# Expert loop: finer-grained hand-offs between the vector, scalar and tensor engines (gather, gate transpose, expert output copy)

A Trainium2 kernel in raw Bass, reviewed for correctness before it was run.

## The reference

~~~python
import math
import jax, jax.numpy as jnp
from jax import lax
import numpy as np
D_MODEL = 1024
BATCH = 1
SEQ = 512
DEPTH = 1
SSD_HEADDIM = 64
SSD_HEADS = 24
SSD_INNER = SSD_HEADS * SSD_HEADDIM
SSD_GROUPS = 4
SSD_STATE = 128
SSD_CONV = 5
SSD_CHUNK = 128
SSD_BC = 2 * SSD_GROUPS * SSD_STATE
XBC_DIM = SSD_INNER + SSD_BC
S5_GROUP = 16
S5_WIDTH = 768
S5_GROUPS = S5_WIDTH // S5_GROUP
S5_STATE = 64
N_BRANCHES = 2
IN_COLS = SSD_INNER + XBC_DIM + 2 * SSD_HEADS + S5_WIDTH + N_BRANCHES * D_MODEL
SPLITS = (SSD_INNER, SSD_INNER + XBC_DIM, SSD_INNER + XBC_DIM + 2 * SSD_HEADS,
          SSD_INNER + XBC_DIM + 2 * SSD_HEADS + S5_WIDTH)
N_EXPERTS = 16
EXPERT_FF = 2816
CAPACITY_FACTOR = 2
DEEPNORM_ALPHA = (2.0 * DEPTH) ** 0.25
DEEPNORM_BETA = (8.0 * DEPTH) ** -0.25
LN_EPS = 1e-5
RMS_EPS = 1e-5
F32 = jnp.float32
kernel_name = "hybrid_ssd_s5_ec_moe_deepnorm"
def _layer_norm(x, g, b):
    xf = x.astype(F32)
    mu = jnp.mean(xf, -1, keepdims=True)
    var = jnp.mean(jnp.square(xf - mu), -1, keepdims=True)
    return ((xf - mu) * lax.rsqrt(var + LN_EPS) * g.astype(F32) + b.astype(F32)).astype(x.dtype)
def _dwconv_centred(x, w, b):
    k = w.shape[0]
    y = lax.conv_general_dilated(x, w[:, None, :].astype(x.dtype), window_strides=(1,),
                                 padding=[(k // 2, k // 2)],
                                 dimension_numbers=('NWC', 'WIO', 'NWC'),
                                 feature_group_count=x.shape[-1])
    return y + b.astype(x.dtype)
def _ssd_scan(xh, dt, a, bm, cm):
    bsz, l, h, p = xh.shape
    g, n = bm.shape[-2:]
    hg = h // g
    q = SSD_CHUNK
    c = l // q
    xdt = (xh.astype(F32) * dt[..., None]).reshape(bsz, c, q, g, hg, p)
    bc = bm.astype(F32).reshape(bsz, c, q, g, n)
    cc = cm.astype(F32).reshape(bsz, c, q, g, n)
    cs = jnp.cumsum((dt * a).reshape(bsz, c, q, g, hg), axis=2)
    seg = cs[:, :, :, None] - cs[:, :, None, :]
    mask = jnp.tril(jnp.ones((q, q), bool))[None, None, :, :, None, None]
    decay = jnp.where(mask, jnp.exp(jnp.where(mask, seg, 0.0)), 0.0)
    cb = jnp.einsum('bcqgn,bcsgn->bcqsg', cc, bc)
    wts = cb[..., None] * decay
    y_diag = jnp.einsum('bcqsgh,bcsghp->bcqghp', wts, xdt)
    last = cs[:, :, -1:]
    xw = xdt * jnp.exp(last - cs)[..., None]
    states = jnp.einsum('bcsgn,bcsghp->bcghpn', bc, xw)
    chunk_decay = jnp.exp(last[:, :, 0])
    def step(carry, inp):
        st, dec = inp
        return carry * dec[..., None, None] + st, carry
    init = jnp.zeros((bsz, g, hg, p, n), F32)
    _, prev = lax.scan(step, init, (jnp.moveaxis(states, 1, 0), jnp.moveaxis(chunk_decay, 1, 0)))
    prev = jnp.moveaxis(prev, 0, 1)
    y_off = jnp.einsum('bcqgn,bcghpn->bcqghp', cc, prev) * jnp.exp(cs)[..., None]
    return (y_diag + y_off).reshape(bsz, l, h, p)
def _ssd_branch(z, xbc, dt_raw, conv_w, conv_b, a_log_f, a_log_b, dt_bias_f, dt_bias_b,
                d_skip, norm_g, w_out):
    bsz, l, _ = z.shape
    xbc = jax.nn.silu(_dwconv_centred(xbc, conv_w, conv_b))
    xs, bm, cm = jnp.split(xbc, [SSD_INNER, SSD_INNER + SSD_BC // 2], axis=-1)
    xh = xs.reshape(bsz, l, SSD_HEADS, SSD_HEADDIM)
    bm = bm.reshape(bsz, l, SSD_GROUPS, SSD_STATE)
    cm = cm.reshape(bsz, l, SSD_GROUPS, SSD_STATE)
    dt_f_raw, dt_b_raw = jnp.split(dt_raw.astype(F32), 2, axis=-1)
    dt_f = jax.nn.softplus(dt_f_raw + dt_bias_f.astype(F32))
    dt_b = jax.nn.softplus(dt_b_raw + dt_bias_b.astype(F32))
    a_f = -jnp.exp(a_log_f.astype(F32))
    a_b = -jnp.exp(a_log_b.astype(F32))
    flip = lambda t: jnp.flip(t, axis=1)
    y_f = _ssd_scan(xh, dt_f, a_f, bm, cm)
    y_b = flip(_ssd_scan(flip(xh), flip(dt_b), a_b, flip(bm), flip(cm)))
    y = y_f + y_b + xh.astype(F32) * d_skip.astype(F32)[:, None]
    y = y.reshape(bsz, l, SSD_INNER) * jax.nn.silu(z.astype(F32))
    y = y.reshape(bsz, l, SSD_GROUPS, SSD_INNER // SSD_GROUPS)
    y = y * lax.rsqrt(jnp.mean(y * y, -1, keepdims=True) + RMS_EPS)
    y = y.reshape(bsz, l, SSD_INNER) * norm_g.astype(F32)
    return y.astype(z.dtype) @ w_out
def _s5_direction(ug, a_re, a_im, log_step, b_re, b_im):
    lam = lax.complex(a_re.astype(F32), a_im.astype(F32))
    step = jnp.exp(log_step.astype(F32))[:, None]
    a_bar = jnp.exp(lam * step)
    b_bar = ((a_bar - 1.0) / lam)[..., None] * lax.complex(b_re.astype(F32), b_im.astype(F32))
    bu = jnp.einsum('blgk,gpk->blgp', ug.astype(F32).astype(jnp.complex64), b_bar)
    a_seq = jnp.broadcast_to(a_bar, (1, ug.shape[1]) + a_bar.shape)
    def combine(e1, e2):
        a1, b1 = e1
        a2, b2 = e2
        return a2 * a1, a2 * b1 + b2
    _, states = lax.associative_scan(combine, (a_seq, bu), axis=1)
    return states
def _s5_branch(u, a_re_f, a_im_f, log_step_f, a_re_b, a_im_b, log_step_b,
               b_re, b_im, c_re, c_im, d_skip, w_glu_a, w_glu_b):
    bsz, l, _ = u.shape
    ug = u.reshape(bsz, l, S5_GROUPS, S5_GROUP)
    s_f = _s5_direction(ug, a_re_f, a_im_f, log_step_f, b_re, b_im)
    s_b = jnp.flip(_s5_direction(jnp.flip(ug, 1), a_re_b, a_im_b, log_step_b, b_re, b_im), 1)
    c = lax.complex(c_re.astype(F32), c_im.astype(F32))
    y = jnp.real(jnp.einsum('blgp,gkp->blgk', s_f + s_b, c)).reshape(bsz, l, S5_WIDTH)
    y = y + u.astype(F32) * d_skip.astype(F32)
    y = jax.nn.gelu(y).astype(u.dtype)
    return (y @ w_glu_a) * jax.nn.sigmoid(y @ w_glu_b)
def _expert_choice_ffn(x, w_router, w_e1, w_e3, w_e2):
    bsz, n, d = x.shape
    cap = CAPACITY_FACTOR * n // N_EXPERTS
    aff = jax.nn.softmax((x @ w_router).astype(F32), axis=-1)
    gate, idx = lax.top_k(jnp.swapaxes(aff, 1, 2), cap)
    xin = jax.vmap(lambda xb, ib: xb[ib])(x, idx)
    hid = jax.nn.silu(jnp.einsum('becd,edf->becf', xin, w_e1)) * jnp.einsum('becd,edf->becf', xin, w_e3)
    y = jnp.einsum('becf,efd->becd', hid, w_e2) * gate[..., None].astype(x.dtype)
    flat_idx = (idx + (jnp.arange(bsz, dtype=idx.dtype) * n)[:, None, None]).reshape(-1)
    out = jax.ops.segment_sum(y.reshape(-1, d), flat_idx, num_segments=bsz * n)
    return out.reshape(bsz, n, d)
def _layer(h, w_in, conv_w, conv_b, ssd_a_log_f, ssd_a_log_b, ssd_dt_bias_f, ssd_dt_bias_b,
           ssd_d, ssd_norm_g, w_out_ssd, s5_a_re_f, s5_a_im_f, s5_log_step_f, s5_a_re_b,
           s5_a_im_b, s5_log_step_b, s5_b_re, s5_b_im, s5_c_re, s5_c_im, s5_d, w_glu_a, w_glu_b,
           w_o, ln1_g, ln1_b, w_router, w_e1, w_e3, w_e2, ln2_g, ln2_b):
    proj = h @ w_in
    z, xbc, dt_raw, u, gates = jnp.split(proj, SPLITS, axis=-1)
    y_a = _ssd_branch(z, xbc, dt_raw, conv_w, conv_b, ssd_a_log_f, ssd_a_log_b,
                      ssd_dt_bias_f, ssd_dt_bias_b, ssd_d, ssd_norm_g, w_out_ssd)
    y_b = _s5_branch(u, s5_a_re_f, s5_a_im_f, s5_log_step_f, s5_a_re_b, s5_a_im_b, s5_log_step_b,
                     s5_b_re, s5_b_im, s5_c_re, s5_c_im, s5_d, w_glu_a, w_glu_b)
    g_a, g_b = jnp.split(gates, 2, axis=-1)
    mix = jax.nn.sigmoid(g_a) * y_a + jax.nn.sigmoid(g_b) * y_b
    h = _layer_norm(DEEPNORM_ALPHA * h + mix @ w_o, ln1_g, ln1_b)
    h = _layer_norm(DEEPNORM_ALPHA * h + _expert_choice_ffn(h, w_router, w_e1, w_e3, w_e2), ln2_g, ln2_b)
    return h
def setup_inputs(seed: int = 0) -> dict:
    key = jax.random.key(seed)
    ks = iter(jax.random.split(key, 48))
    L_ = DEPTH
    def nrm(shape, scale):
        return jax.random.normal(next(ks), (L_,) + shape, F32) * scale
    def unif(shape, lo, hi):
        return jax.random.uniform(next(ks), (L_,) + shape, F32, lo, hi)
    def dt_bias():
        dt = jnp.exp(unif((SSD_HEADS,), math.log(1e-3), math.log(1e-1)))
        return dt + jnp.log(-jnp.expm1(-dt))
    a_im_base = jnp.pi * jnp.arange(S5_STATE, dtype=F32)
    inp = {}
    inp["x"] = jax.random.normal(next(ks), (BATCH, SEQ, D_MODEL), F32)
    inp["w_in"] = nrm((D_MODEL, IN_COLS), D_MODEL ** -0.5)
    inp["conv_w"] = nrm((SSD_CONV, XBC_DIM), SSD_CONV ** -0.5)
    inp["conv_b"] = nrm((XBC_DIM,), 0.01)
    inp["ssd_a_log_f"] = jnp.log(unif((SSD_HEADS,), 1.0, 16.0))
    inp["ssd_a_log_b"] = jnp.log(unif((SSD_HEADS,), 1.0, 16.0))
    inp["ssd_dt_bias_f"] = dt_bias()
    inp["ssd_dt_bias_b"] = dt_bias()
    inp["ssd_d"] = 1.0 + nrm((SSD_HEADS,), 0.1)
    inp["ssd_norm_g"] = 1.0 + nrm((SSD_INNER,), 0.02)
    inp["w_out_ssd"] = nrm((SSD_INNER, D_MODEL), SSD_INNER ** -0.5)
    inp["s5_a_re_f"] = -0.5 + nrm((S5_GROUPS, S5_STATE), 0.01)
    inp["s5_a_im_f"] = a_im_base + nrm((S5_GROUPS, S5_STATE), 0.01)
    inp["s5_log_step_f"] = unif((S5_GROUPS,), math.log(1e-3), math.log(1e-1))
    inp["s5_a_re_b"] = -0.5 + nrm((S5_GROUPS, S5_STATE), 0.01)
    inp["s5_a_im_b"] = a_im_base + nrm((S5_GROUPS, S5_STATE), 0.01)
    inp["s5_log_step_b"] = unif((S5_GROUPS,), math.log(1e-3), math.log(1e-1))
    inp["s5_b_re"] = nrm((S5_GROUPS, S5_STATE, S5_GROUP), (2 * S5_GROUP) ** -0.5)
    inp["s5_b_im"] = nrm((S5_GROUPS, S5_STATE, S5_GROUP), (2 * S5_GROUP) ** -0.5)
    inp["s5_c_re"] = nrm((S5_GROUPS, S5_GROUP, S5_STATE), S5_STATE ** -0.5)
    inp["s5_c_im"] = nrm((S5_GROUPS, S5_GROUP, S5_STATE), S5_STATE ** -0.5)
    inp["s5_d"] = nrm((S5_WIDTH,), 1.0)
    inp["w_glu_a"] = nrm((S5_WIDTH, D_MODEL), S5_WIDTH ** -0.5)
    inp["w_glu_b"] = nrm((S5_WIDTH, D_MODEL), S5_WIDTH ** -0.5)
    inp["w_o"] = nrm((D_MODEL, D_MODEL), DEEPNORM_BETA * D_MODEL ** -0.5)
    inp["ln1_g"] = 1.0 + nrm((D_MODEL,), 0.02)
    inp["ln1_b"] = nrm((D_MODEL,), 0.02)
    inp["w_router"] = nrm((D_MODEL, N_EXPERTS), D_MODEL ** -0.5)
    inp["w_e1"] = nrm((N_EXPERTS, D_MODEL, EXPERT_FF), D_MODEL ** -0.5)
    inp["w_e3"] = nrm((N_EXPERTS, D_MODEL, EXPERT_FF), D_MODEL ** -0.5)
    inp["w_e2"] = nrm((N_EXPERTS, EXPERT_FF, D_MODEL), DEEPNORM_BETA * EXPERT_FF ** -0.5)
    inp["ln2_g"] = 1.0 + nrm((D_MODEL,), 0.02)
    inp["ln2_b"] = nrm((D_MODEL,), 0.02)
    return inp
def reference(x, w_in, conv_w, conv_b, ssd_a_log_f, ssd_a_log_b, ssd_dt_bias_f, ssd_dt_bias_b,
              ssd_d, ssd_norm_g, w_out_ssd, s5_a_re_f, s5_a_im_f, s5_log_step_f, s5_a_re_b,
              s5_a_im_b, s5_log_step_b, s5_b_re, s5_b_im, s5_c_re, s5_c_im, s5_d, w_glu_a, w_glu_b,
              w_o, ln1_g, ln1_b, w_router, w_e1, w_e3, w_e2, ln2_g, ln2_b):
    h = x
    for i in range(DEPTH):
        h = _layer(h, w_in[i], conv_w[i], conv_b[i], ssd_a_log_f[i], ssd_a_log_b[i],
                   ssd_dt_bias_f[i], ssd_dt_bias_b[i], ssd_d[i], ssd_norm_g[i], w_out_ssd[i],
                   s5_a_re_f[i], s5_a_im_f[i], s5_log_step_f[i], s5_a_re_b[i], s5_a_im_b[i],
                   s5_log_step_b[i], s5_b_re[i], s5_b_im[i], s5_c_re[i], s5_c_im[i], s5_d[i],
                   w_glu_a[i], w_glu_b[i], w_o[i], ln1_g[i], ln1_b[i], w_router[i], w_e1[i],
                   w_e3[i], w_e2[i], ln2_g[i], ln2_b[i])
    return h
_drawn_inputs = setup_inputs
def setup_inputs(seed=0):
    import zlib
    import numpy as np
    out = dict(_drawn_inputs(seed))
    spreads = {}
    factors = {'conv_b': 8.0,
     'ssd_d': 3.826,
     'ssd_norm_g': 21.216,
     's5_a_re_f': 64.0,
     's5_a_im_f': 49.064,
     's5_log_step_f': 46.264,
     's5_a_re_b': 64.0,
     's5_a_im_b': 47.632,
     's5_log_step_b': 46.096,
     's5_b_re': 46.56,
     's5_b_im': 46.424,
     's5_c_re': 47.352,
     's5_c_im': 46.072,
     'ln1_b': 2.742,
     'ln2_g': 24.356,
     'ln2_b': 23.056,
     'w_glu_b': 18.232,
     's5_d': 2.925,
     'w_glu_a': 2.694}
    for name, (base, spread) in spreads.items():
        noise = np.random.default_rng([zlib.crc32(name.encode()), seed]).standard_normal(out[name].shape)
        drawn = base * np.exp(spread * noise) if base else spread * noise
        out[name] = __import__('jax').numpy.asarray(drawn.astype(out[name].dtype))
    for name, factor in factors.items():
        out[name] = (out[name] * factor).astype(out[name].dtype)
    return out
~~~

## The kernel before

This version passed the check below.

Parts that the change does not touch are left out, as marked.

~~~python
from contextlib import ExitStack
import numpy as np
import concourse.bass as bass
from concourse import mybir
F32 = mybir.dt.float32
ALU = mybir.AluOpType
ACT = mybir.ActivationFunctionType
AX = mybir.AxisListType
P = 128
D_MODEL, SEQ = 1024, 512
KT = D_MODEL // P
TT = SEQ // P
HEADS, HEADDIM, GROUPS = 24, 64, 4
HG = HEADS // GROUPS
GI = HG * HEADDIM
INNER = HEADS * HEADDIM
XBC = INNER + 2 * GROUPS * P
CONV = 5
S5_W, S5_K, S5_P = 768, 16, 64
S5_G = S5_W // S5_K
GP = S5_G // 2
T = 4
NC = SEQ // T
PARAMS = 22
QB = 4
NQ = GP // QB
COL_Z, COL_XBC = 0, INNER
COL_DT = COL_XBC + XBC
COL_U = COL_DT + 2 * HEADS
COL_GA = COL_U + S5_W
COL_GB = COL_GA + D_MODEL
EXPERTS, FF = 16, 2816
CAP = 2 * SEQ // EXPERTS
FC = 256
NCH = FF // FC
ALPHA = 2.0 ** 0.25
EPS = 1e-5
TWO_PI = 2 * np.pi
# ... lines 39 to 41 left out
ROUND = 12582912.0
PI_LIM = 3.1415925
# ... lines 44 to 84 left out
def encoder(nc, A, out):
    SL = weight_slices()
    FIRST_GATE = 3
    FIRST_XBC = FIRST_GATE + 4
    FIRST_Z = FIRST_XBC + XBC // 512
    GATES = 4 * TT
    EARLY = 4
    FIRST_MIX = FIRST_Z + GROUPS
    NW = 2
    w_dram = {"w_in": A["w_in"][0], "w_out": A["w_out_ssd"][0], "glu_a": A["w_glu_a"][0],
              "glu_b": A["w_glu_b"][0], "w_o": A["w_o"][0]}
    u_dram = nc.dram_tensor("u_scratch", (S5_W, T, NC), F32, kind="Internal").ap()
    y_dram = nc.dram_tensor("y_scratch", (S5_W, T, NC), F32, kind="Internal").ap()
    g_dram = nc.dram_tensor("gate_scratch", (4, P, TT, 512), F32, kind="Internal").ap()
    toep_dram = nc.dram_tensor("toeplitz_scratch", (S5_W, (2 * T - 1) * S5_K), F32, kind="Internal").ap()
    with ExitStack() as ctx:
        WORDS = 53200
        arena = ctx.enter_context(nc.sbuf_tensor("arena", [P, WORDS], F32))
        ps = ctx.enter_context(nc.psum_tensor("ps", [P, 8, 512], F32))
        def sem(name):
            return ctx.enter_context(nc.semaphore(name))
        C = Space(arena, 0, 2300)
# ... lines 107 to 118 left out
        R = Space(arena, C0, W0)
# ... lines 120 to 123 left out
        S = Space(arena, R.at, W0)
        x_nat = S.take(TT, D_MODEL)
        vbd = x_nat.rearrange("p a b -> p (a b)").rearrange("p (n g d r c) -> p n g d r c", n=2, g=QB, d=2, r=2)
        U = S.take(GP, NC)
        M = S.take(GP, P)
# ... lines 129 to 140 left out
        LEVELS = 7
# ... lines 142 to 145 left out
        E = Space(arena, S.at, W0)
# ... lines 147 to 151 left out
        X = S.take(2, 2, 2, QB, NC)
# ... lines 153 to 155 left out
        Z_AHEAD = 2
        S = Space(arena, yT_at, W0)
# ... lines 158 to 173 left out
        S = Space(arena, S.at, W0)
        dmat, uf, emat, gmat = S.take(HG, P), S.take(HG, P), S.take(HG, P), S.take(2, HG, P)
        S = Space(arena, S2.at - 4 * SEQ, W0)
        rhs_f, rhs_b = S.take(HG, P), S.take(HG, P)
        S = Space(arena, mix_at, W0)
# ... lines 179 to 181 left out
        RING = 12 * 2048
        S = Space(arena, max(S.at, C0 + RING), W0)
# ... lines 184 to 201 left out
        S = Space(arena, C0 + RING, mix_end)
# ... lines 203 to 229 left out
        def _(sp):
# ... lines 231 to 279 left out
            for q in range(NQ):
                toeplitz_blocks(q)
                if q >= 1:
                    y_to_dram(q - 1)
                while i < FIRST_XBC + 2 and EARLY + 2 * (q + 1) >= TT * (i - 1 - FIRST_GATE):
                    slices(i, i + 1)
                    i += 1
# ... lines 287 to 304 left out
            with sp.Fori(0, EXPERTS // 4) as it:
                for u in range(2):
                    for c in range(NCH):
                        i = NCH * u + c
                        for kind in range(6):
                            which, e = divmod(kind, 2)
                            w = w_e[which][bass.ds(4 * it + 2 * u + e, 1)].rearrange("a m n -> (a m) n")
                            if which < 2:
                                src = w.rearrange("(k p) f -> p k f", p=P)[:, :, FC * c:FC * c + FC]
                                dst = ring[:, kind, i % 2].rearrange("p (k f) -> p k f", k=KT)
                            else:
                                src = w[FC * c:FC * c + FC].rearrange("(j p) d -> p j d", p=P)
                                dst = ring[:, kind, i % 2].rearrange("p (j d) -> p j d", j=2)
                            sp.wait_ge(w_used[kind], 2 * NCH * it + i + 1)
                            sp.dma_start(dst, src).then_inc(w_loaded[kind][i % 2], 16)
            for c in range(TT):
# ... lines 321 to 323 left out
        def state_maps(eng, n, tmp, q):
# ... lines 325 to 328 left out
            for d in range(2):
                powers = pt[:, 1, :, 0, gs, 1:] if d == 0 else pt[:, 0, :, 1, gs, 0:T]
                b_re, b_im = (mid2(bbar[:, d, r, gs, :], T) for r in range(2))
                p_re, p_im = (last(powers[:, r], S5_K) for r in range(2))
# ... lines 333 to 338 left out
                if d == 0:
                    n.link(ins)
                else:
                    ins.then_inc(s.w_ready, 1)
                    eng.wait_ge(s.w_ready, q + 1)
                    n.wait()
        @block.gpsimd
        def _(pool):
            n = Steps(pool, s.pool_step)
            n.link(pool.memset(ones, 1.0))
            pool.memset(eps_col, EPS).then_inc(s.consts_ready, 1)
            for m, step, op in ((ident, 1, ALU.is_equal), (m_le, 1, ALU.is_ge), (m_gt, -1, ALU.is_gt), (m_ge, -1, ALU.is_ge), (m_lt, 1, ALU.is_gt)):
                pool.affine_select(out=m, in_=ones, pattern=[[step, P]], compare_op=op, fill=0.0, base=0,
                                   channel_multiplier=-step).then_inc(s.consts_ready, 1)
# ... lines 353 to 361 left out
            def tables(q, d):
# ... lines 363 to 368 left out
                for k in range(LEVELS):
# ... lines 370 to 377 left out
                    if k < LEVELS - 1:
                        n.link(ins)
                    else:
                        ins.then_inc(s.tab_ready, 1)
                        n.wait()
# ... lines 383 to 406 left out
        def _(act):
# ... lines 408 to 437 left out
            for c in range(S5_W // P):
                act.wait_ge(s.u_ps, c + 1)
                f(uT[:, c, :].rearrange("p (s c) -> p c s", s=T), ps[:, c % 2, :].rearrange("p (c s) -> p c s", s=T),
                  ACT.Copy).then_inc(s.u_copied, 1)
                act.wait_ge(s.u_copied, c + 1)
                act.dma_start(u_dram[P * c:P * (c + 1)], uT[:, c, :].rearrange("p (s c) -> p s c", s=T)).then_inc(s.u_stored, 16)
# ... lines 444 to 463 left out
            H = HEADS
# ... lines 465 to 470 left out
            def block_diagonal(q):
# ... lines 472 to 479 left out
                for b in range(2):
                    p, c = slice(64 * b, 64 * b + 64), slice(64 * b, 64 * b + 64)
                    for d in range(2):
                        i0 = S5_K if d == 0 else 0
                        f(vbd[p, q % 2, :, d, :, c], vc[p, q % 2, :, d, :, i0:i0 + 64], ACT.Copy)
                        f(wbd[p, :, d, :, c], wc[p, :, d, :, :], ACT.Copy)
                        r = f(bpad[p, :, d, :, S5_K * b:S5_K * b + S5_K],
                              bbar[p, d, :, QB * q:QB * q + QB, :].rearrange("p r g k -> p g r k"), ACT.Copy)
                r.then_inc(s.bd_ready, 1)
            def gelu(q):
# ... lines 490 to 497 left out
            for q in range(NQ):
                for j in range(QB):
                    i = QB * q + j
                    act.wait_ge(s.wT_ps, i + 1)
                    if i >= 2:
                        act.wait_ge(s.F_ps, i - 1)
                    f(wT[:, i % 2].rearrange("p a b -> p (a b)"), ps[:, 5 + i % 2, :], ACT.Copy).then_inc(s.wT_copied, 1)
                t = EARLY + 2 * q
                if q >= 1:
# ... lines 507 to 515 left out
            for b in range(XBC // 512 + 1):
                for j in range(4):
                    i = 4 * b + j
                    if i < 20:
                        act.wait_ge(s.xbc_ps, i + 1)
                        if b >= 1:
                            act.wait_ge(s.conv_done, 4 * b)
                        f(xraw[:, j, 2:2 + SEQ], ps[:, i % 2, :], ACT.Copy).then_inc(s.xbc_raw, 1)
                for j in range(4):
                    i = 4 * (b - 1) + j
                    if 0 <= i < 16:
                        act.wait_ge(s.nat_ps, i + 1)
                        src = ps[:, 2 + i % 2, :].rearrange("p (c w) -> p c w", c=TT)
                        dst = xs[:, :, P * i:P * i + P] if i < 12 else bn[:, :, P * (i - 12):P * (i - 11)]
                        f(dst, src, ACT.Copy).then_inc(s.nat_copied, 1)
                for j in range(4):
                    i = 4 * b + j
                    if i < 20:
                        act.wait_ge(s.conv_done, i + 1)
                        if 4 <= i < 12:
                            act.wait_ge(s.nat_ps, i - 3)
                        dst = xc[:, j, :] if i < 12 else (bT[:, i - 12, :] if i < 16 else cT[:, i - 16, :])
                        f(dst, cacc[:, j, :], ACT.Silu).then_inc(s.silu_done, 1)
            def z_gate(g, c):
                act.wait_ge(s.z_ps, g * TT + c + 1)
                if g >= 2 and c == 0:
                    act.wait_ge(s.gate_ready, (g - 1) * TT)
                f(zg[g % 2][:, c, :], ps[:, int(g * TT + c == 1), 0:GI], ACT.Silu).then_inc(s.z_silu, 1)
# ... lines 544 to 548 left out
            def y_copied(i):
                g, c = divmod(i, TT)
                act.wait_ge(s.yt_ps, i + 1)
                for j in range(3):
                    f(yT[:, 3 * g + j, P * c:P * c + P], ps[:, 1, P * j:P * (j + 1)], ACT.Copy,
                      scale=norm_g[:, 3 * g + j:3 * g + j + 1]).then_inc(s.yt_copied, 1)
            z_gate(0, 0)
# ... lines 556 to 558 left out
            for i in range(GROUPS * TT):
# ... lines 560 to 568 left out
                elif c == TT - 2:
                    act.wait_ge(s.yT5_loaded, 16)
                    for k in range(S5_W // P):
                        f(ysT[:, k, :].rearrange("p (c s) -> p c s", s=T), ty5[:, k, :].rearrange("p (s c) -> p c s", s=T),
                          ACT.Copy).then_inc(s.ysT_ready, 1)
            y_copied(GROUPS * TT - 1)
            for half in range(2):
# ... lines 576 to 582 left out
            def mix_transposed(c):
                for j in range(2):
                    act.wait_ge(s.mixT_ps, 2 * c + j + 1)
                    if c >= 2:
                        act.wait_ge(s.wo_ps, 2 * (c - 1))
                    f(mixT[:, c % 2, 4 * j:4 * j + 4, :].rearrange("p a b -> p (a b)"), ps[:, 2 * j, :], ACT.Copy).then_inc(s.mixT_copied, 1)
            def deviation(c):
                act.wait_ge(s.var_ready, c + 1)
                f(mv[:, c, 2:3], mv[:, c, 1:2], ACT.Sqrt, bias=eps_col).then_inc(s.std_ready, 1)
            def h_transposed(c):
                for j in range(2):
                    act.wait_ge(s.hT_ps, 2 * c + j + 1)
                    if c >= 1:
                        act.wait_ge(s.logit_ps, c)
                    f(hT[:, 4 * j:4 * j + 4, :].rearrange("p a b -> p (a b)"), ps[:, 1, :], ACT.Copy).then_inc(s.hT_copied, 1)
                f(acc[:, c, :], h[:, c, :], ACT.Copy, scale=ALPHA).then_inc(s.acc_init, 1)
            for c in range(TT + 3):
                if 3 <= c:
                    h_transposed(c - 3)
                if c < TT:
                    mix_transposed(c)
                if 2 <= c < TT + 2:
                    deviation(c - 2)
            act.wait_ge(s.h_ready, TT)
            for i, name in enumerate(("ln2_g", "ln2_b")):
                act.dma_start(lnrow[:, i, :], A[name][0].partition_broadcast(P)).then_inc(s.ln_loaded, 16)
            act.wait_ge(s.max_ready, 1)
            for c in range(TT):
                r = f(ex_t[:, c, :], logit[:, c, :], ACT.Exp, bias=sm[:, 1, c:c + 1], accum_out=sm[:, 2, c:c + 1])
            r.then_inc(s.rexp_done, 1)
            act.wait_ge(s.affT_ps, 1)
            f(affT, ps[0:EXPERTS, 3, :], ACT.Copy).then_inc(s.affT_copied, 1)
            act.wait_ge(s.slot_ps, 1)
            f(slotv, ps[:, 4, 0:TT * EXPERTS].rearrange("p (c e) -> p c e", c=TT), ACT.Copy).then_inc(s.slots_ready, 1)
            with act.Fori(0, EXPERTS // 4) as it:
                for u in range(2):
                    for j in range(2):
                        act.wait_ge(s.xin_ps, 4 * it + 2 * u + j + 1)
                        f(xin[:, 4 * j:4 * j + 4, :].rearrange("p a b -> p (a b)"), ps[:, 5 + j, :], ACT.Copy).then_inc(s.xin_copied, 1)
                    act.wait_ge(s.selT_ps, 2 * it + u + 1)
                    f(selgT.rearrange("p a b -> p (a b)"), ps[:, 7, :], ACT.Copy).then_inc(s.selT_copied, 1)
                    for c in range(NCH):
                        i = NCH * u + c
                        act.wait_ge(w_used[3], 2 * NCH * it + i + 3)
                        f(s_h1[:, i % 2, :], ps[:, i % 2, 0:256], ACT.Silu).then_inc(s.silu_pair, 1)
                        act.wait_ge(s.hidT_ps, 2 * NCH * it + i + 1)
                        f(hidT[:, i % 2].rearrange("p a b -> p (a b)"), ps[:, 2, 256 * (i % 2):256 * (i % 2) + 256], ACT.Copy).then_inc(s.hidT_copied, 1)
                    act.wait_ge(w_used[5], 2 * NCH * it + NCH * (u + 1) + 2)
                    f(ye, ps[:, 3:5, :].rearrange("p a b -> p (a b)"), ACT.Copy).then_inc(s.ye_copied, 1)
            act.wait_ge(s.ln2_var, TT)
            f(mv[:, :, 2:3], mv[:, :, 1:2], ACT.Sqrt, bias=eps_col).then_inc(s.ln2_std, 1)
        @block.tensor
        def _(pe):
            def mm(out, lhsT, rhs, a, z):
                return pe.matmul(out, lhsT, rhs, start=a, stop=z)
            used = [0]
            def slice_wait():
                i = used[0]
                pe.wait_ge(slice_loaded[i % NW], 16 * (i // NW + 1))
                used[0] += 1
                return wring[:, i % NW]
            def before(m, c):
                sigmoids, products = (0, 3), (1, 2, 4, 5)
                if m in sigmoids:
                    return s.mix_sig, sigmoids.index(m) * TT + c + 1
                return s.mix_read, products.index(m) * TT + c + 1
            pe.wait_ge(s.consts_ready, 8)
            for i in range(2 * TT):
                c, j = divmod(i, 2)
                pe.wait_ge(x_loaded[c], 16)
                if i >= 2:
                    pe.wait_ge(s.xT_copied, i - 1)
                for k in range(4):
                    r = pe.transpose(ps[:, i % 2, P * k:P * k + P], x_nat[:, c, P * (4 * j + k):P * (4 * j + k + 1)], ident)
                r.then_inc(s.xT_ps, 1)
            def parameters_transposed():
                pe.wait_ge(s.params_loaded, 16 * PARAMS)
                pe.wait_ge(s.ls_filled, 1)
                for r in range(2):
                    for q in range(GP // 8):
                        pe.transpose(ps[:, 2 + r, P * q:P * q + P], c_nat[:, q, r, :], ident)
                for i in range(6):
                    pe.transpose(ps[:, 4, GP * i:GP * i + GP], par_raw[:, i, :], ident[0:GP, 0:GP])
                pe.transpose(ps[:, 4, 144:264], vec_a, ident[0:120, 0:120])
                pe.transpose(ps[:, 4, 264:276], vec_b, ident[0:12, 0:12])
                pe.transpose(ps[0:2 * S5_K, 4, 276:300], vec_d, ident[0:GP, 0:GP]).then_inc(s.vec_ps, 1)
            pe.wait_ge(s.xT_copied, KT)
            for i in range(S5_W // P):
                if i in (0, 4):
                    w = slice_wait()
                if i == 1:
                    parameters_transposed()
                if i >= 2:
                    pe.wait_ge(s.u_copied, i - 1)
# ... lines 677 to 696 left out
            H = HEADS
# ... lines 698 to 700 left out
            def toeplitz(q):
# ... lines 702 to 705 left out
                for d in range(2):
                    i0 = 0 if d == 0 else S5_K
                    for g in range(QB):
                        at = (d * QB + g) * 64
# ... lines 710 to 712 left out
            def states(q):
# ... lines 714 to 717 left out
                for g in range(QB + 1):
                    if g < QB:
# ... lines 720 to 722 left out
                        for k in range(4):
                            r = pe.transpose(ps[:, 5 + i % 2, P * k:P * k + P], wbd[:, g, k // 2, k % 2, :], ident)
                        r.then_inc(s.wT_ps, 1)
                    if g >= 1:
# ... lines 727 to 762 left out
            for b in range(XBC // 512 + 1):
# ... lines 764 to 774 left out
                for j in range(4):
                    i = 4 * (b - 1) + j
                    if 0 <= i < 16:
                        pe.wait_ge(s.silu_done, i + 1)
                        if i >= 2:
                            pe.wait_ge(s.nat_copied, i - 1)
                        src = xc[:, j, :] if i < 12 else bT[:, i - 12, :]
                        for c in range(TT):
                            r = pe.transpose(ps[:, 2 + i % 2, P * c:P * c + P], src[:, P * c:P * c + P], ident)
                        r.then_inc(s.nat_ps, 1)
            def z_tile(g, c, w):
# ... lines 786 to 812 left out
            def y_products(i):
                g, c = divmod(i, TT)
                q = slice(P * c, P * c + P)
                ahead = 2 * min(c, TT - 1) if g + 1 < GROUPS else 0
                pe.wait_ge(s.carried, 6 * (g + 1) + ahead)
                if i >= 1:
# ... lines 819 to 828 left out
            def y_transposed(i):
# ... lines 830 to 832 left out
                for j in range(3):
                    r = pe.transpose(ps[:, 1, P * j:P * (j + 1)], ty[:, 4, P * j:P * j + P], ident)
                r.then_inc(s.yt_ps, 1)
            w = slice_wait()
# ... lines 837 to 847 left out
            for i in range(GROUPS * TT):
# ... lines 849 to 854 left out
                if i + Z_AHEAD < GROUPS * TT:
                    if (i + Z_AHEAD) % TT == 0:
                        w = slice_wait()
                    z_tile(*divmod(i + Z_AHEAD, TT), w)
                if g + 1 < GROUPS and c < TT - 1:
                    pe.wait_ge(s.y_read, i + 1)
                    added_states(g + 1, c)
            nk = 6
            for m in range(6):
                lhs, halves = (yT, 2) if m % 3 == 2 else (ysT, 1)
                if m == 0:
                    pe.wait_ge(s.ysT_ready, S5_W // P)
# ... lines 867 to 873 left out
                for half in range(halves):
                    w = slice_wait()
                    for c in range(TT):
                        if half == 0 and m >= 2:
                            pe.wait_ge(*before(m - 2, c))
                        for kk in range(nk):
                            r = mm(ps[:, m_bank[m % 2][c], :], lhs[:, nk * half + kk, P * c:P * c + P], w[:, kk, :],
                                   half == 0 and kk == 0, half == halves - 1 and kk == nk - 1)
                        if half == halves - 1:
                            r.then_inc(s.mix_ps, 1)
# ... lines 884 to 886 left out
            def mix_transposed(c):
                pe.wait_ge(s.mix_ready, TT + c + 1)
                if c == 0:
                    pe.wait_ge(*before(4, TT - 1))
                else:
                    pe.wait_ge(s.mixT_copied, 2 * c)
                for j in range(2):
                    for k in range(4):
                        kk = 4 * j + k
                        r = pe.transpose(ps[:, 2 * j, P * k:P * k + P], mix[:, c, P * kk:P * kk + P], ident)
                    r.then_inc(s.mixT_ps, 1)
            def out_product(c):
                pe.wait_ge(s.mixT_copied, 2 * (c + 1))
                if c == 1:
                    pe.wait_ge(s.mix_read, 4 * TT)
                if c >= 2:
                    pe.wait_ge(s.wo_read, 2 * (c - 1))
                for j in range(2):
                    if c == 0:
                        w_o.append(slice_wait())
                    for k in range(KT):
                        r = mm(ps[:, o_bank[c % 2][j], :], mixT[:, c % 2, k, :], w_o[j][:, k, :], k == 0, k == KT - 1)
                    r.then_inc(s.wo_ps, 1)
            def router(c):
                pe.wait_ge(s.h_ready, c + 1)
                for j in range(2):
                    if 2 * c + j >= 1:
                        pe.wait_ge(s.hT_copied, 2 * c + j)
                    for k in range(4):
                        kk = 4 * j + k
                        r = pe.transpose(ps[:, 1, P * k:P * k + P], h[:, c, P * kk:P * kk + P], ident)
                    r.then_inc(s.hT_ps, 1)
                pe.wait_ge(s.hT_copied, 2 * (c + 1))
                pe.wait_ge(s.wr_loaded, 16)
                for k in range(KT):
                    r = mm(ps[:, 5, EXPERTS * c:EXPERTS * c + EXPERTS], hT[:, k, :], w_r[:, k, :], k == 0, k == KT - 1)
                r.then_inc(s.logit_ps, 1)
            for c in range(TT + 3):
                if 3 <= c:
                    router(c - 3)
                if c < TT:
                    mix_transposed(c)
                if 1 <= c <= TT:
                    out_product(c - 1)
                if c == 1:
                    pe.wait_ge(s.mix_ready, 2 * TT)
                    for k in range(6):
                        pe.nop().then_inc(w_used[k], 2)
            pe.wait_ge(s.aff_ready, 1)
            for c in range(TT):
                r = pe.transpose(ps[0:EXPERTS, 3, P * c:P * c + P], aff[:, c, :], ident)
            r.then_inc(s.affT_ps, 1)
            pe.wait_ge(s.slotT_ready, 1)
            for c in range(TT):
                r = pe.transpose(ps[:, 4, EXPERTS * c:EXPERTS * c + EXPERTS], cum[:, P * c:P * c + P], ident[0:EXPERTS, 0:EXPERTS])
            r.then_inc(s.slot_ps, 1)
            with pe.Fori(0, EXPERTS // 4) as it:
                for u in range(2):
                    pair = 2 * it + u
                    pe.wait_ge(s.sel_ready, pair + 1)
                    for j in range(2):
                        for k in range(4):
                            for c in range(TT):
                                kk = 4 * j + k
                                r = mm(ps[:, 5 + j, P * k:P * k + P], h[:, c, P * kk:P * kk + P],
                                       sel[:, c].rearrange("p a b -> p (a b)"), c == 0, c == TT - 1)
                        r.then_inc(s.xin_ps, 1)
                    for c in range(TT):
                        r = pe.transpose(ps[:, 7, P * c:P * c + P], selg[:, c].rearrange("p a b -> p (a b)"), ident)
                    r.then_inc(s.selT_ps, 1)
                    pe.wait_ge(s.xin_copied, 2 * pair + 2)
                    def hidden(i, which):
                        for e in range(2):
                            pe.wait_ge(w_loaded[2 * which + e][i % 2], 16 * NCH * it + 16 * (i // 2 + 1))
                        for k in range(KT):
                            for e in range(2):
                                w = ring[:, 2 * which + e, i % 2].rearrange("p (k f) -> p k f", k=KT)
                                r = mm(ps[64 * e:64 * e + 64, i % 2, FC * which:FC * which + FC],
                                       xin[:, k, 64 * e:64 * e + 64], w[:, k, :], k == 0, k == KT - 1)
                                if k == KT - 1:
                                    r.then_inc(w_used[2 * which + e], 1)
                        return r
                    def turn(i):
                        pe.wait_ge(s.hid_ready, 2 * NCH * it + i + 1)
                        for j in range(2):
                            r = pe.transpose(ps[:, 2, 256 * (i % 2) + P * j:256 * (i % 2) + P * j + P], hid[:, i % 2, P * j:P * j + P], ident)
                        r.then_inc(s.hidT_ps, 1)
                    def down(i, c):
                        pe.wait_ge(s.hidT_copied, 2 * NCH * it + i + 1)
                        for e in range(2):
                            pe.wait_ge(w_loaded[4 + e][i % 2], 16 * NCH * it + 16 * (i // 2 + 1))
                        for j in range(2):
                            for n in range(2):
                                for e in range(2):
                                    w = ring[:, 4 + e, i % 2].rearrange("p (j d) -> p j d", j=2)
                                    r = mm(ps[64 * e:64 * e + 64, 3 + n, :], hidT[:, i % 2, j, 64 * e:64 * e + 64],
                                           w[:, j, 512 * n:512 * n + 512], c == 0 and j == 0, c == NCH - 1 and j == 1)
                                    if j == 1 and n == 1:
                                        r.then_inc(w_used[4 + e], 1)
                    for c in range(NCH):
                        i = NCH * u + c
                        if i >= 2:
                            pe.wait_ge(s.hid_ready, 2 * NCH * it + i - 1)
                        hidden(i, 0)
                        if c >= 1:
                            turn(i - 1)
                        hidden(i, 1)
                        if c >= 1:
                            down(i - 1, c - 1)
                    turn(NCH * u + NCH - 1)
                    down(NCH * u + NCH - 1, NCH - 1)
                    pe.wait_ge(s.ye_copied, pair + 1)
                    pe.wait_ge(s.selT_copied, pair + 1)
                    for k in range(2 * TT):
                        c, j = divmod(k, 2)
                        if k >= 2:
                            pe.wait_ge(s.acc_added, 2 * TT * pair + k - 1)
                        mm(ps[:, 5 + k % 2, :], selgT[:, c, :], ye[:, 512 * j:512 * j + 512], True, True).then_inc(s.sc_ps, 1)
                    pe.wait_ge(s.acc_added, 2 * TT * pair + 2 * TT)
        @block.vector
        def _(dve):
            n = Steps(dve, s.dve_step)
            tt, ts, stt = dve.tensor_tensor, dve.tensor_scalar, dve.scalar_tensor_tensor
            def reduce_phase(out, x, k, tmp, ready=None):
                n.link(ts(k, x, 1.0 / TWO_PI, ROUND, ALU.mult, ALU.add))
                n.link(ts(k, k, -ROUND, None, ALU.add))
                n.link(stt(tmp, k, -PI_1, x, ALU.mult, ALU.add))
                n.link(stt(out, k, -PI_2, tmp, ALU.mult, ALU.add))
                n.link(stt(tmp, k, -PI_3, out, ALU.mult, ALU.add))
                r = ts(out, tmp, PI_LIM, -PI_LIM, ALU.min, ALU.max)
                if ready is None:
                    n.link(r)
                else:
                    r.then_inc(ready, 1)
                    dve.wait_ge(ready, 1)
            def cmul(o_re, o_im, a_re, a_im, b_re, b_im, t):
                tt(t[0], a_re, b_re, ALU.mult)
                tt(t[1], a_im, b_im, ALU.mult)
                tt(t[2], a_re, b_im, ALU.mult)
                n.link(tt(t[3], a_im, b_re, ALU.mult))
                tt(o_re, t[0], t[1], ALU.subtract)
                n.link(tt(o_im, t[2], t[3], ALU.add))
            def maps(q):
                gs = slice(QB * q, QB * q + QB)
                if q >= 1:
                    dve.wait_ge(s.v_ready, q)
                if q >= 2:
                    dve.wait_ge(s.toep_ps, q - 1)
                    dve.wait_ge(s.bd_ready, q - 1)
                tv = [x.rearrange("p g c -> p (g c)")[:, 0:QB * 80].rearrange("p (g i k) -> p g i k", g=QB, k=S5_K) for x in (zr, zi, t1, t2)]
                for d in range(2):
                    powers = pt[:, d, :, d, gs, :]
                    out = vc[:, q % 2]
                    c_re, c_im = (mid2(c_map[:, r, gs, :], T + 1) for r in range(2))
                    p_re, p_im = (last(powers[:, r], S5_K) for r in range(2))
                    for t, (x, y) in enumerate(((p_re, c_re), (p_im, c_im), (p_re, c_im), (p_im, c_re))):
                        n.done(tt(tv[t], x, y, ALU.mult))
                    n.wait()
                    n.done(tt(out[:, :, d, 0, :].rearrange("p g (i k) -> p g i k", k=S5_K), tv[0], tv[1], ALU.subtract))
                    ins = stt(out[:, :, d, 1, :], tv[2].rearrange("p g i k -> p g (i k)"), -1.0,
                               tv[3].rearrange("p g i k -> p g (i k)"), ALU.mult, ALU.subtract)
                    if d == 0:
                        n.link(ins)
                    else:
                        ins.then_inc(s.v_ready, 1)
                        n.wait()
# ... lines 1053 to 1068 left out
            n.done(dve.tensor_copy(d_col, ps[0:32, 4, 276:300]))
            n.done(tt(eye2, ident[0:32, 0:16], ident[0:32, 16:32], ALU.add))
            dve.tensor_copy(par.rearrange("p a b c -> p (a b c)"), ps[:, 4, 0:6 * GP]).then_inc(s.par_ready, 1)
            dve.wait_ge(s.par_ready, 1)
# ... lines 1073 to 1159 left out
            def recur(q, d):
# ... lines 1161 to 1164 left out
                F = [ps[:, 2 * d + r, :].rearrange("p (g c) -> p g c", g=QB) for r in range(2)]
                if d == 1:
                    F = [x[:, :, ::-1] for x in F]
# ... lines 1168 to 1185 left out
                L = NC - 1
                for r, (x, y, op) in enumerate(((zr, t1, ALU.subtract), (zi, t2, ALU.add))):
                    o = X[:, q % 2, d, r]
                    o = o[:, :, 1:] if d == 0 else o[:, :, 0:L][:, :, ::-1]
                    ins = tt(o, x[:, :, 0:L], y[:, :, 0:L], op)
                ins.then_inc(s.X_ready, 1)
# ... lines 1192 to 1205 left out
            for b in range(XBC // 512):
                n.wait()
                for j in range(4):
                    i = 4 * b + j
                    for k in range(CONV):
                        if k == 0:
# ... lines 1212 to 1214 left out
                            r = ts(cacc[:, j], xraw[:, j, 0:SEQ], conv_w[:, i, 0:1], conv_b[:, i:i + 1], ALU.mult, ALU.add)
                        else:
                            dve.wait_ge(s.conv_tap, (CONV - 1) * i + k)
                            r = stt(cacc[:, j], xraw[:, j, k:k + SEQ], conv_w[:, i, k:k + 1], cacc[:, j], ALU.mult, ALU.add)
                        r.then_inc(s.conv_tap if k < CONV - 1 else s.conv_done, 1)
            n.wait()
            dve.wait_ge(s.nat_copied, 16)
# ... lines 1222 to 1231 left out
            def carry(g, j):
                for d, c in ((0, j), (1, TT - 1 - j)):
                    i = 6 * g + 2 * j + d
                    h0 = d * HEADS + HG * g
                    to = st[:, g % 2, d, j if d == 0 else TT - 2 - j]
                    if j:
                        was = st[:, g % 2, d, j - 1 if d == 0 else TT - 1 - j]
                        dve.wait_ge(s.carried, i - 1)
                        n.link(tt(h3(to), h3(was), bc(e_all[:, c, h0:h0 + HG]), ALU.mult))
                        dve.wait_ge(s.st_ps, i + 1)
                        tt(to, to, ps[:, 6 + d, 0:GI], ALU.add).then_inc(s.carried, 1)
                    else:
                        dve.wait_ge(s.st_ps, i + 1)
                        dve.tensor_copy(to, ps[:, 6 + d, 0:GI]).then_inc(s.carried, 1)
# ... lines 1246 to 1259 left out
            for i in range(GROUPS * TT):
                g, c = divmod(i, TT)
                f, b = slice(HG * g, HG * g + HG), slice(HEADS + HG * g, HEADS + HG * g + HG)
                gi = slice(GI * g, GI * g + GI)
                more = g + 1 < GROUPS and c < TT - 1
                if more:
                    weighted_x(g + 1, c)
# ... lines 1267 to 1275 left out
                n.wait()
                for y in ([y1] if c >= 1 else []) + ([y2] if c < TT - 1 else []):
                    n.link(tt(y0, y0, y, ALU.add))
                tt(y0, y0, ps[:, 5, 0:GI], ALU.add).then_inc(s.y_read, 1)
# ... lines 1280 to 1344 left out
            for r in range(CAP // 8):
                src = affT if r == 0 else work
                n.link(dve.max(top8[:, r, :], src))
                n.link(dve.match_replace(work, top8[:, r, :], src, -1.0))
# ... lines 1349 to 1353 left out
            with dve.Fori(0, EXPERTS // 4) as it:
                for u in range(2):
                    pair = 2 * it + u
                    e0 = bass.ds(4 * it + 2 * u, 2)
                    numbers = slot_no.unsqueeze(1).unsqueeze(1).to_broadcast([P, TT, 2, CAP])
                    tt(sel, numbers, last(slotv[:, :, e0], CAP), ALU.is_equal).then_inc(s.sel_built, 1)
                    dve.wait_ge(s.sel_built, pair + 1)
                    tt(selg, sel, last(aff[:, :, e0], CAP), ALU.mult).then_inc(s.sel_ready, 1)
                    for c in range(NCH):
                        i = NCH * u + c
                        dve.wait_ge(s.silu_pair, 2 * NCH * it + i + 1)
                        if i >= 2:
                            dve.wait_ge(s.hidT_ps, 2 * NCH * it + i - 1)
                        tt(hid[:, i % 2, :], s_h1[:, i % 2, :], ps[:, i % 2, 256:512], ALU.mult).then_inc(s.hid_ready, 1)
                    for k in range(2 * TT):
                        c, j = divmod(k, 2)
                        o = acc[:, c, 512 * j:512 * j + 512]
                        dve.wait_ge(s.sc_ps, 2 * TT * pair + k + 1)
                        tt(o, o, ps[:, 5 + k % 2, :], ALU.add).then_inc(s.acc_added, 1)
                    dve.wait_ge(s.acc_added, 2 * TT * pair + 2 * TT)
            dve.wait_ge(s.ln_loaded, 64)
            for c in range(TT):
# ... lines 1376 to 1385 left out
NAMES = ["x", "w_in", "conv_w", "conv_b", "ssd_a_log_f", "ssd_a_log_b", "ssd_dt_bias_f", "ssd_dt_bias_b", "ssd_d",
# ... lines 1387 to 1389 left out
def kernel(**inputs):
# ... lines 1391 to 1394 left out
    aps = {n: nc.dram_tensor(f"in_{n}", arrays[f"in_{n}"].shape, F32, kind="ExternalInput").ap() for n in NAMES}
    out = nc.dram_tensor("out", (1, SEQ, D_MODEL), F32, kind="ExternalOutput").ap()
# ... lines 1397 to 1399 left out
~~~

## The change

The change shortens the tensor engine's stalls at the start and end of each expert pair. The gather matmuls now start once `sel` is built, without waiting for the gated copy `selg`, and the first hidden products start on the first half of `xin`. The transposes of `selg` move behind the first hidden product, where their operand should already be ready. At the end of a pair, `ye` is copied in two halves so that the first scatter product can start while the second half is still being copied.

~~~diff
--- before.py
+++ after.py
@@ -627,9 +627,10 @@
                         f(s_h1[:, i % 2, :], ps[:, i % 2, 0:256], ACT.Silu).then_inc(s.silu_pair, 1)
                         act.wait_ge(s.hidT_ps, 2 * NCH * it + i + 1)
                         f(hidT[:, i % 2].rearrange("p a b -> p (a b)"), ps[:, 2, 256 * (i % 2):256 * (i % 2) + 256], ACT.Copy).then_inc(s.hidT_copied, 1)
                     act.wait_ge(w_used[5], 2 * NCH * it + NCH * (u + 1) + 2)
-                    f(ye, ps[:, 3:5, :].rearrange("p a b -> p (a b)"), ACT.Copy).then_inc(s.ye_copied, 1)
+                    for j in range(2):
+                        f(ye[:, 512 * j:512 * j + 512], ps[:, 3 + j, :], ACT.Copy).then_inc(s.ye_copied, 1)
             act.wait_ge(s.ln2_var, TT)
             f(mv[:, :, 2:3], mv[:, :, 1:2], ACT.Sqrt, bias=eps_col).then_inc(s.ln2_std, 1)
         @block.tensor
         def _(pe):
@@ -942,24 +943,22 @@
             r.then_inc(s.slot_ps, 1)
             with pe.Fori(0, EXPERTS // 4) as it:
                 for u in range(2):
                     pair = 2 * it + u
-                    pe.wait_ge(s.sel_ready, pair + 1)
+                    pe.wait_ge(s.sel_built, pair + 1)
                     for j in range(2):
                         for k in range(4):
                             for c in range(TT):
                                 kk = 4 * j + k
                                 r = mm(ps[:, 5 + j, P * k:P * k + P], h[:, c, P * kk:P * kk + P],
                                        sel[:, c].rearrange("p a b -> p (a b)"), c == 0, c == TT - 1)
                         r.then_inc(s.xin_ps, 1)
-                    for c in range(TT):
-                        r = pe.transpose(ps[:, 7, P * c:P * c + P], selg[:, c].rearrange("p a b -> p (a b)"), ident)
-                    r.then_inc(s.selT_ps, 1)
-                    pe.wait_ge(s.xin_copied, 2 * pair + 2)
                     def hidden(i, which):
                         for e in range(2):
                             pe.wait_ge(w_loaded[2 * which + e][i % 2], 16 * NCH * it + 16 * (i // 2 + 1))
                         for k in range(KT):
+                            if i == NCH * u and which == 0 and k % 4 == 0:
+                                pe.wait_ge(s.xin_copied, 2 * pair + 1 + k // 4)
                             for e in range(2):
                                 w = ring[:, 2 * which + e, i % 2].rearrange("p (k f) -> p k f", k=KT)
                                 r = mm(ps[64 * e:64 * e + 64, i % 2, FC * which:FC * which + FC],
                                        xin[:, k, 64 * e:64 * e + 64], w[:, k, :], k == 0, k == KT - 1)
@@ -989,18 +988,24 @@
                             pe.wait_ge(s.hid_ready, 2 * NCH * it + i - 1)
                         hidden(i, 0)
                         if c >= 1:
                             turn(i - 1)
+                        else:
+                            pe.wait_ge(s.sel_ready, pair + 1)
+                            for k in range(TT):
+                                r = pe.transpose(ps[:, 7, P * k:P * k + P], selg[:, k].rearrange("p a b -> p (a b)"), ident)
+                            r.then_inc(s.selT_ps, 1)
                         hidden(i, 1)
                         if c >= 1:
                             down(i - 1, c - 1)
                     turn(NCH * u + NCH - 1)
                     down(NCH * u + NCH - 1, NCH - 1)
-                    pe.wait_ge(s.ye_copied, pair + 1)
                     pe.wait_ge(s.selT_copied, pair + 1)
                     for k in range(2 * TT):
                         c, j = divmod(k, 2)
-                        if k >= 2:
+                        if k < 2:
+                            pe.wait_ge(s.ye_copied, 2 * pair + k + 1)
+                        else:
                             pe.wait_ge(s.acc_added, 2 * TT * pair + k - 1)
                         mm(ps[:, 5 + k % 2, :], selgT[:, c, :], ye[:, 512 * j:512 * j + 512], True, True).then_inc(s.sc_ps, 1)
                     pe.wait_ge(s.acc_added, 2 * TT * pair + 2 * TT)
         @block.vector
~~~

## The check

The check is the build for the chip, then a run in the instruction-level simulator with its race detector on. The run must end, and the outputs must be finite and agree with the reference within bounds. The ways it can end:

A. it passes
B. a data race: two accesses to the same memory (SBUF, PSUM or DRAM) that nothing orders, a PSUM bank conflict among them
C. a semaphore race: a wait that different increments can meet, or an increment or clear that is not ordered with a wait and can change what the wait sees
D. deadlock or hang: instructions wait on each other for ever, whether the build finds the cycle, the simulator stops, or the run times out
E. NaN or inf turns up in an output or on the way
F. wrong values: finite, but they differ from the reference by more than the check allows
G. a read of memory that was never written or still holds another tile's data, or an access out of bounds
H. the build refuses the kernel: no space, an operand or instruction that the hardware rules do not allow, or a check of the builder such as low-precision accumulation
I. the chip stops the program with an error

## The review, before the run

The change touches `sel`, `selg`, `xin`, `selgT`, `ye`, PSUM banks 0, 1 and 3 to 7, and the semaphores `sel_built`, `sel_ready`, `xin_copied`, `selT_ps` and `ye_copied`.

**Deadlock through the moved transposes.** This place deserves the least trust.
- The scalar engine's order per pair is: two `xin` copies, wait `selT_ps`, copy `selgT`, then the chunk loop.
- The tensor engine's order is now: gather, `hidden(i, 0)`, wait `sel_ready`, four transposes, `hidden(i, 1)`.
- `hidden(i, 0)` needs only `xin_copied` and the weights. The scalar engine gives both `xin` increments before it blocks on `selT_ps`.
- `sel_ready` comes from the vector engine directly after `sel_built`, before its first wait on `silu_pair`.
- The first Silu waits for `w_used[3]`, raised in `hidden(i, 1)`, after the transposes. No cycle exists.
- The branch is taken at c = 0 only, so `selT_ps` still rises once per pair against `2 * it + u + 1`.

**`xin_copied`.** There are two increments per pair. The waits are `2 * pair + 1 + k // 4` at k = 0 and k = 4, so 2·pair+1 covers `xin[:, 0:4]` and 2·pair+2 covers `xin[:, 4:8]`. The condition `i == NCH * u and which == 0` selects the first product of either u (i = 0 or 11). Later products follow in program order. The scalar engine may write the second half while the tensor engine reads the first, and the two ranges are disjoint. Rewriting `xin` for the next pair waits on a later `xin_ps`, behind all hidden products of this pair.

**`ye_copied`.** There are now two increments per pair, 16 in all. The waits are 2·pair+1 at k = 0 (j = 0, first half) and 2·pair+2 at k = 1 (j = 1, second half). Both copies follow the `w_used[5]` wait, whose last increment is on the final `down` matmul (j = 1, n = 1, e = 1). Bank 4 is being read while the scatter writes bank 5, so no bank is shared. Both waits precede the next pair's `down`, so banks 3 and 4 are free by then. The next write of `ye` follows the next pair's `w_used[5]`, after this pair's scatter.

**`sel` and `selg`.** `sel_built` is raised by the instruction that writes `sel`, which is all that the gather reads besides `h`. The vector engine reading `sel` for `selg` at the same time is read against read. Both are rewritten only after the vector engine has seen every `sc_ps` of the pair, which lies behind the gather and the transposes.

**Arena aliasing.** `selg` may now be written while `xin` is written. Before the change the scalar engine already copied `xin` while the tensor engine read `selg`, with nothing ordering them, so the two cannot overlap. `aff`, `slotv` and `slot_no` are read again for every pair and cannot overlap `xin`.

**Banks 5 and 6.** Gather output is read by the scalar engine, and both `xin_copied` waits come before the scatter overwrites it. The closing `acc_added` wait protects the next gather.

**Bank 7.** It is written by the transposes and read by the `selgT` copy. `selT_copied` is still awaited before the scatter, so the next pair's transposes are ordered. Its previous user lies before the loop, and the write is now later than it was.

**Banks 0 and 1.** The existing `hid_ready` wait precedes `hidden(i, 0)`: for i = 11 it asks for 22·it+10, so chunk 9 is done. At i = 0 and 1 of a later trip, the previous `turn` calls and the closing wait cover it. Under the Trainium skill's PSUM page, a starting matmul clears the written-bits of its own bank and quadrants, so transposes into bank 7 do not disturb groups in banks 0 and 1.

**Python scope and shapes.** The new inner loop uses `k`, not `c`, so `down(i - 1, c - 1)` keeps its index. `ye[:, 512 * j:512 * j + 512]` and `ps[:, 3 + j, :]` are both [128, 512]. The wait expressions have forms the code already uses.

**Numerics.** The same products and sums run in the same order.

Chances: A 95%, B 1.5%, C 0.5%, D 1%, E 0.3%, F 0.7%, G 0.3%, H 0.5%, I 0.2%.
Forecast: A

## The result

The version passed the check.

## Which parts matter

Each of these was run through the same check:

- the change without its part at lines 631 to 631 (from `f(ye, ps[:, 3:5, :].rearrange("p a b -> p (a b)"), ACT.Copy).then_inc(`) of the kernel before: deadlocked ("DeadlockException: Deadlock detected! / simulate(): machine quiescent with 11 timeline(s) still parked — deadlock: /   core 0 I-2686: parked on SemWait { wait: SyncWait { sync_type: semaphore, id: 209, ant_name: Some("xin_ps"), wait_mode: sem_ge_reg, wait_value: None, wait_reg: Some("Activation_tmp_2683") }, receive_overhead_ns: 8 }")
- the change without its part at lines 946 to 946 (from `pe.wait_ge(s.sel_ready, pair + 1)`) of the kernel before: passed the check
- the change without its part at lines 954 to 957 (from `for c in range(TT):`) of the kernel before: failed with a data race ("RaceCondition: Single-core race (core 0) / READ(arena) without proper synchronization with prior op WRITE(arena) which is DVE instruction #971, but this READ is only synchronized with DVE instructions through #970. / Prior Instruction I-8066 : DVE TensorTensor out=[dt.float32@arena_set+27389:[[53200, 128], [1, 512]]] in=[dt.float32@arena_set+26877:[[53200, 128], [1, 512]], dt.float32@arena_set:R[DVE_tmp_8071][[53200, 128], [16, 4], [1, 2], [0, 64]]] op=AluOpType.mult  update:S[sel_ready]++1")

## Why

The change loosens one wait, moves one consumer and splits two hand-offs. Each is safe because every access still stands behind a wait that covers it and each wait's count is reached, and two of the runs with a part left out show what happens otherwise.

**`selg` and the loosened gather wait.** The vector engine writes `sel` and raises `sel_built`, then writes `selg` and raises `sel_ready`. The gather reads only `h` and `sel`, so `pe.wait_ge(s.sel_built, pair + 1)` covers it. The transposes read `selg`. They now stand after `hidden(i, 0)`, directly behind `pe.wait_ge(s.sel_ready, pair + 1)`.

- With the old transposes and the old `xin_copied` wait put back after the gather, and the rest of the change kept, the run failed with a race. The unsynchronised write is the vector multiply marked `update:S[sel_ready]++1`, and the read was ordered only through the vector instruction before it. That fits a read of `selg` guarded by `sel_built` alone.
- With the old gather wait on `sel_ready` kept, the version passed. The looser wait is therefore not needed for correctness. It needs the transposes to have a wait on `sel_ready` of their own, which the move gives them, but moving them does not need it.

**`ye_copied`.** The scalar engine now raises it twice per pair, once per half of `ye`. The tensor engine waits for `2 * pair + k + 1` at k = 0 and k = 1, which are the halves j = 0 and j = 1. Later products follow in program order.

With the old single copy restored, pair 0 gives one increment while k = 1 asks for two.

- In the tensor engine's code, that wait stands before pair 1's gather, which raises `xin_ps`.
- In the scalar engine's code, pair 0's `ye` copy is followed by pair 1's wait on `xin_ps`, for 3.
- So the tensor engine stops at k = 1, and the scalar engine stops on `xin_ps`, whose next increment lies behind that stop.

The message prints a scalar-engine wait on `xin_ps`. The tensor engine's position is not printed and follows from the count.

**`xin_copied`.** The copies raise it twice per pair. `hidden` waits for 2·pair+1 at k = 0 and 2·pair+2 at k = 4, where `xin[:, 4:8]` is first read. The condition `i == NCH * u and which == 0` selects i = 0 and i = 11. Keeping only the wait for 2·pair+1 at k = 0 would let k = 4 read a half still being copied. That slip was not run.

**No cycle through the moved transposes.** The scalar engine gives both `xin_copied` increments before it waits on `selT_ps`. The tensor engine needs only those, weights and earlier `hid_ready` counts to pass `hidden(i, 0)`. The vector engine raises `sel_ready` before its first wait on `silu_pair`. The `else` branch runs at c = 0 alone, so `selT_ps` still rises once per pair.

**PSUM banks.** The first scatter product writes bank 5 while the scalar engine may read bank 4 for the second half of `ye`. Banks 5 and 6 were released by the `xin_copied` waits. Bank 7 is released by `selT_copied`, still awaited before the scatter, and its transposes fall between finished groups.

**Not settled.** No run isolates the split `xin_copied` wait or a dropped `sel_ready` wait before the moved transposes. No timing is shown, so nothing says how much any part gains.

## On a chip

The change adds no new kind of instruction. Its new PSUM overlaps, such as a scalar read of bank 4 beside a matmul write to bank 5, fall on different banks, which the Trainium skill's page "PSUM — Partial Sum Buffer" reports as running clean. No chip run and no timing are shown, so both correctness and any gain on hardware remain open.

## The review in hindsight

The forecast was right. Two steps decided it. One was that `sel` "is all that the gather reads besides `h`", with the transposes placed after their own wait on `sel_ready`. The other was the count of `ye_copied`: two increments per pair against waits of 2·pair+1 and 2·pair+2. Two of the three runs with a part left out broke, one on the move of the transposes and one on that count.

There is one real gap. The review treated the moved transposes mainly as a deadlock risk and named that as the place deserving the least trust. It listed their wait on `sel_ready`, but never said that loosening the gather's wait is safe only because the transposes, which read `selg`, now stand behind that wait of their own. The run that kept the old transposes failed with a data race, not a deadlock. The dependence was visible in the code: the old `sel_ready` wait guarded both the gather and the transposes that followed it.

## What to carry to other kernels

When a wait is replaced by an earlier one, list every later instruction that relied on the old wait, not only the one next to it. Check that each, and any access on another engine that was ordered through it, either touches nothing, by read or by write, that only the old wait ordered, or stands behind the old wait itself or another wait or an explicit drain that covers it; here the run that left the transposes of `selg` behind the earlier wait alone ended in a data race.

When a copy is split into pieces, change the increments per trip and the wait values together. One side alone left the consumer waiting for a count that never came.
